# Overlapping the second output-norm reduction with the sparse prompt attention, using separate scratch buffers

A Trainium2 kernel in raw Bass, reviewed for correctness before it was run.

## The reference

~~~python
import math
import jax, jax.numpy as jnp
from jax import lax
import numpy as np
D_MODEL = 2048
BATCH = 1
SEQ = 256
DEPTH = 1
DEC_BATCH = 8
DEC_SEQ = 16
PAST_LEN = 128
CHUNK = 64
Q_BLOCK = 128
SPARSE_Q_BLOCK = CHUNK
MLA_HEADS = D_MODEL // 256
MLA_NOPE = 128
MLA_ROPE = 64
MLA_V = 128
KV_LORA = 512
DSA_HEADS = D_MODEL // 256
DSA_HEAD_DIM = 128
IDX_HEADS = 16
IDX_DIM = 64
TOPK_MAX = 256
N_BUCKETS = 32
MAX_DISTANCE = 128
ROPE_THETA = 10000.0
EPS = 1e-6
WIDTH_A = MLA_HEADS * MLA_V
WIDTH_B = DSA_HEADS * DSA_HEAD_DIM
MIX_WIDTH = WIDTH_A + WIDTH_B
IN_SPLITS = (MLA_HEADS * (MLA_NOPE + MLA_ROPE), KV_LORA, MLA_ROPE, WIDTH_A,
             WIDTH_B, WIDTH_B, WIDTH_B, IDX_HEADS * IDX_DIM, IDX_DIM, IDX_HEADS, WIDTH_B)
IN_WIDTH = sum(IN_SPLITS)
kernel_name = "hybrid_mla_dsa_streaming_step"
def rmsnorm(x, gain):
    xf = x.astype(jnp.float32)
    y = xf * lax.rsqrt(jnp.mean(xf * xf, axis=-1, keepdims=True) + EPS)
    return (y * gain.astype(jnp.float32)).astype(x.dtype)
def rope(x, pos):
    half = x.shape[-1] // 2
    freqs = jnp.power(ROPE_THETA, -jnp.arange(half, dtype=jnp.float32) / half)
    ang = pos.astype(jnp.float32)[:, None] * freqs
    ang = ang.reshape(ang.shape[0], *([1] * (x.ndim - 3)), half)
    cos, sin = jnp.cos(ang).astype(x.dtype), jnp.sin(ang).astype(x.dtype)
    x1, x2 = x[..., :half], x[..., half:]
    return jnp.concatenate([x1 * cos - x2 * sin, x2 * cos + x1 * sin], axis=-1)
def rel_bucket(rel):
    nb = N_BUCKETS // 2
    max_exact = nb // 2
    n = jnp.abs(rel)
    nf = jnp.maximum(n, 1).astype(jnp.float32)
    large = max_exact + (jnp.log(nf / max_exact) / math.log(MAX_DISTANCE / max_exact)
                         * (nb - max_exact)).astype(jnp.int32)
    large = jnp.minimum(large, nb - 1)
    return jnp.where(rel > 0, nb, 0) + jnp.where(n < max_exact, n, large)
def chunk_mask(q_pos, k_pos):
    return (k_pos[None, :] // CHUNK) <= (q_pos[:, None] // CHUNK)
def sweep(fn, q_args, q_pos, block):
    T = q_pos.shape[0]
    if T % block != 0:
        return fn(q_args, q_pos)
    nb = T // block
    def to_blocks(a):
        return jnp.moveaxis(a.reshape(a.shape[0], nb, block, *a.shape[2:]), 1, 0)
    out = lax.map(lambda args: fn(args[0], args[1]),
                  (tuple(to_blocks(a) for a in q_args), q_pos.reshape(nb, block)))
    out = jnp.moveaxis(out, 0, 1)
    return out.reshape(out.shape[0], T, *out.shape[3:])
def mla_attend(q_lat, q_rope, ckv, krope, q_pos, k_pos):
    s = (jnp.einsum('bthc,bsc->bhts', q_lat, ckv, preferred_element_type=jnp.float32)
         + jnp.einsum('bthr,bsr->bhts', q_rope, krope, preferred_element_type=jnp.float32))
    s = s * (MLA_NOPE + MLA_ROPE) ** -0.5
    s = jnp.where(chunk_mask(q_pos, k_pos), s, -jnp.inf)
    p = jax.nn.softmax(s, axis=-1).astype(ckv.dtype)
    return jnp.einsum('bhts,bsc->bthc', p, ckv)
def dsa_attend(q, q_idx, w_idx, q_pos, k, v, k_idx, rel_bias):
    S = k.shape[1]
    topk = min(TOPK_MAX, S // 4)
    k_pos = jnp.arange(S, dtype=jnp.int32)
    dots = jnp.einsum('btge,bse->btgs', q_idx, k_idx, preferred_element_type=jnp.float32) * IDX_DIM ** -0.5
    score = jnp.einsum('btgs,btg->bts', jax.nn.relu(dots), w_idx.astype(jnp.float32))
    score = jnp.where(chunk_mask(q_pos, k_pos)[None], score, -jnp.inf)
    top_val, sel = lax.top_k(score, topk)
    valid = jnp.isfinite(top_val)
    gather = jax.vmap(lambda a, i: a[i])
    k_sel = gather(k, sel)
    v_sel = gather(v, sel)
    bias = rel_bias[rel_bucket(sel - q_pos[None, :, None])]
    s = (jnp.einsum('bthd,btkhd->bhtk', q, k_sel, preferred_element_type=jnp.float32) * DSA_HEAD_DIM ** -0.5
         + jnp.moveaxis(bias, -1, 1).astype(jnp.float32))
    s = jnp.where(valid[:, None], s, -jnp.inf)
    p = jax.nn.softmax(s, axis=-1).astype(v.dtype)
    return jnp.einsum('bhtk,btkhd->bthd', p, v_sel)
def mixer_layer(x, c, pos, past, w_ada, b_ada, ln_gain, w_in, kv_gain, w_uk, w_uv, rel_bias,
                out_gain_a, out_gain_b, w_out):
    B, T = x.shape[0], x.shape[1]
    mod = jnp.einsum('bd,de->be', jax.nn.silu(c), w_ada) + b_ada
    shift, scale, gate = jnp.split(mod, 3, axis=-1)
    h = rmsnorm(x, ln_gain) * (1 + scale[:, None]) + shift[:, None]
    proj = jnp.einsum('btd,de->bte', h, w_in)
    split_at = np.cumsum(IN_SPLITS)[:-1].tolist()
    q_a, ckv, krope, g_a, q_b, k_b, v_b, q_i, k_i, w_i, g_b = jnp.split(proj, split_at, axis=-1)
    q_a = q_a.reshape(B, T, MLA_HEADS, MLA_NOPE + MLA_ROPE)
    q_rope = rope(q_a[..., MLA_NOPE:], pos)
    q_lat = jnp.einsum('bthn,hnc->bthc', q_a[..., :MLA_NOPE], w_uk)
    ckv = rmsnorm(ckv, kv_gain)
    krope = rope(krope, pos)
    q_b = q_b.reshape(B, T, DSA_HEADS, DSA_HEAD_DIM)
    k_b = k_b.reshape(B, T, DSA_HEADS, DSA_HEAD_DIM)
    v_b = v_b.reshape(B, T, DSA_HEADS, DSA_HEAD_DIM)
    q_i = q_i.reshape(B, T, IDX_HEADS, IDX_DIM)
    w_i = w_i * IDX_HEADS ** -0.5
    new_rows = (ckv, krope, k_b, v_b, k_i)
    if past is None:
        keys = new_rows
    else:
        keys = tuple(jnp.concatenate([p, n], axis=1) for p, n in zip(past, new_rows))
    all_ckv, all_krope, all_k, all_v, all_ki = keys
    k_pos = jnp.arange(all_ckv.shape[1], dtype=jnp.int32)
    o_lat = sweep(lambda qs, qp: mla_attend(qs[0], qs[1], all_ckv, all_krope, qp, k_pos),
                  (q_lat, q_rope), pos, Q_BLOCK)
    o_a = jnp.einsum('bthc,hvc->bthv', o_lat, w_uv).reshape(B, T, WIDTH_A)
    o_b = sweep(lambda qs, qp: dsa_attend(qs[0], qs[1], qs[2], qp, all_k, all_v, all_ki, rel_bias),
                (q_b, q_i, w_i), pos, SPARSE_Q_BLOCK).reshape(B, T, WIDTH_B)
    y = jnp.concatenate([rmsnorm(o_a, out_gain_a) * jax.nn.silu(g_a),
                         rmsnorm(o_b, out_gain_b) * jax.nn.silu(g_b)], axis=-1)
    out = jnp.einsum('bte,ed->btd', y, w_out)
    return x + gate[:, None] * out, new_rows
def setup_inputs(seed: int = 0) -> dict:
    key = jax.random.key(seed)
    ks = jax.random.split(key, 24)
    nrm = lambda k, shape, s=1.0: jax.random.normal(k, shape, jnp.float32) * s
    return {
        "x_prompt": nrm(ks[0], (BATCH, SEQ, D_MODEL)),
        "x_sample": nrm(ks[1], (DEC_BATCH, DEC_SEQ, D_MODEL)),
        "cache_mla_ckv": nrm(ks[2], (DEPTH, DEC_BATCH, PAST_LEN, KV_LORA)),
        "cache_mla_krope": nrm(ks[3], (DEPTH, DEC_BATCH, PAST_LEN, MLA_ROPE)),
        "cache_dsa_k": nrm(ks[4], (DEPTH, DEC_BATCH, PAST_LEN, DSA_HEADS, DSA_HEAD_DIM)),
        "cache_dsa_v": nrm(ks[5], (DEPTH, DEC_BATCH, PAST_LEN, DSA_HEADS, DSA_HEAD_DIM)),
        "cache_idx_k": nrm(ks[6], (DEPTH, DEC_BATCH, PAST_LEN, IDX_DIM)),
        "c_prompt": nrm(ks[7], (BATCH, D_MODEL)),
        "c_sample": nrm(ks[8], (DEC_BATCH, D_MODEL)),
        "w_ada": nrm(ks[9], (DEPTH, D_MODEL, 3 * D_MODEL), 0.5 * D_MODEL ** -0.5),
        "b_ada": nrm(ks[10], (DEPTH, 3 * D_MODEL), 0.02),
        "ln_gain": 1.0 + nrm(ks[11], (DEPTH, D_MODEL), 0.02),
        "w_in": nrm(ks[12], (DEPTH, D_MODEL, IN_WIDTH), D_MODEL ** -0.5),
        "mla_kv_gain": 1.0 + nrm(ks[13], (DEPTH, KV_LORA), 0.02),
        "w_uk": nrm(ks[14], (DEPTH, MLA_HEADS, MLA_NOPE, KV_LORA), KV_LORA ** -0.5),
        "w_uv": nrm(ks[15], (DEPTH, MLA_HEADS, MLA_V, KV_LORA), KV_LORA ** -0.5),
        "rel_bias": nrm(ks[16], (N_BUCKETS, DSA_HEADS), 0.5),
        "out_gain_a": 1.0 + nrm(ks[17], (DEPTH, WIDTH_A), 0.02),
        "out_gain_b": 1.0 + nrm(ks[18], (DEPTH, WIDTH_B), 0.02),
        "w_out": nrm(ks[19], (DEPTH, MIX_WIDTH, D_MODEL), MIX_WIDTH ** -0.5),
        "final_gain": 1.0 + nrm(ks[20], (D_MODEL,), 0.02),
    }
def reference(x_prompt, x_sample, cache_mla_ckv, cache_mla_krope, cache_dsa_k, cache_dsa_v, cache_idx_k,
              c_prompt, c_sample, w_ada, b_ada, ln_gain, w_in, mla_kv_gain, w_uk, w_uv, rel_bias,
              out_gain_a, out_gain_b, w_out, final_gain):
    pos_p = jnp.arange(x_prompt.shape[1], dtype=jnp.int32)
    pos_s = cache_mla_ckv.shape[2] + jnp.arange(x_sample.shape[1], dtype=jnp.int32)
    xp, xs = x_prompt, x_sample
    rows_p, rows_s = [], []
    for l in range(DEPTH):
        lw = (w_ada[l], b_ada[l], ln_gain[l], w_in[l], mla_kv_gain[l], w_uk[l], w_uv[l], rel_bias,
              out_gain_a[l], out_gain_b[l], w_out[l])
        xp, rp = mixer_layer(xp, c_prompt, pos_p, None, *lw)
        past = (cache_mla_ckv[l], cache_mla_krope[l], cache_dsa_k[l], cache_dsa_v[l], cache_idx_k[l])
        xs, rs = mixer_layer(xs, c_sample, pos_s, past, *lw)
        rows_p.append(rp)
        rows_s.append(rs)
    y_prompt = rmsnorm(xp, final_gain)
    y_sample = rmsnorm(xs, final_gain)
    ckv_p = jnp.stack([r[0] for r in rows_p])
    krope_p = jnp.stack([r[1] for r in rows_p])
    k_p = jnp.stack([r[2] for r in rows_p])
    v_p = jnp.stack([r[3] for r in rows_p])
    idxk_p = jnp.stack([r[4] for r in rows_p])
    ckv_s = jnp.stack([r[0] for r in rows_s])
    krope_s = jnp.stack([r[1] for r in rows_s])
    k_s = jnp.stack([r[2] for r in rows_s])
    v_s = jnp.stack([r[3] for r in rows_s])
    idxk_s = jnp.stack([r[4] for r in rows_s])
    return (y_prompt, y_sample, ckv_p, krope_p, k_p, v_p, idxk_p, ckv_s, krope_s, k_s, v_s, idxk_s)
_drawn_inputs = setup_inputs
def setup_inputs(seed=0):
    import zlib
    import numpy as np
    out = dict(_drawn_inputs(seed))
    spreads = {}
    factors = {'mla_kv_gain': 7.98,
     'out_gain_a': 156.158,
     'out_gain_b': 162.162,
     'final_gain': 23.331,
     'cache_mla_ckv': 8.0,
     'cache_mla_krope': 8.0}
    for name, (base, spread) in spreads.items():
        noise = np.random.default_rng([zlib.crc32(name.encode()), seed]).standard_normal(out[name].shape)
        drawn = base * np.exp(spread * noise) if base else spread * noise
        out[name] = __import__('jax').numpy.asarray(drawn.astype(out[name].dtype))
    for name, factor in factors.items():
        out[name] = (out[name] * factor).astype(out[name].dtype)
    return out
~~~

## The kernel before

This version passed the check below.

Parts that the change does not touch are left out, as marked.

~~~python
from contextlib import ExitStack
import numpy as np
import concourse.bass as bass
from concourse import mybir
F32 = mybir.dt.float32
F32R = mybir.dt.float32r
ALU = mybir.AluOpType
ACT = mybir.ActivationFunctionType
AX = mybir.AxisListType
P = 128
D = 2048
KT = D // P
NT = 3
TOK = NT * P
SEQ, DB, DS, PAST = 256, 8, 16, 128
HEADS, HD, ROPE, LORA = 8, 128, 64, 512
CB = LORA // P
IH, IE = 16, 64
NKEY = PAST + DS
CHUNK = 64
EPS = 1e-6
TOPK_P, TOPK_S = min(256, SEQ // 4), min(256, NKEY // 4)
PAD_S = -TOPK_S % 8
NEG = -float(2.0 ** 100)
TAKEN = -3.0e38
BIG = 3.0e38
MLA_SCALE = float(HD + ROPE) ** -0.5
DSA_SCALE = float(HD) ** -0.5
IDX_SCALE = float(IE) ** -0.5 * float(IH) ** -0.5
NDELTA = 2 * SEQ
QA0, CKV0, KR0, GA0 = 0, 1536, 2048, 2112
QB0, KB0, VB0, QI0, KI0, WI0, GB0 = 3136, 4160, 5184, 6208, 7232, 7296, 7312
RAW, SPLIT = 8, 4
LEAD = SPLIT - 1
UCOL = 1024
NPB = 5
GL = 4
MQ = 4
# ... lines 39 to 49 left out
CHUNKS = chunks()
CHUNK_OF = {ch[:2]: c for c, ch in enumerate(CHUNKS)}
TAIL = 3
# ... lines 53 to 79 left out
UNITS = units()
FIRST_UNIT = {ch[:2]: UNITS.index((c, 0)) for c, ch in enumerate(CHUNKS)}
WHOLE = ("ada", "gate")
SPLIT_UNITS = [u for u, (c, _) in enumerate(UNITS) if CHUNKS[c][0] not in WHOLE]
SPLIT_OF = {u: n for n, u in enumerate(SPLIT_UNITS)}
GB3_UNITS = [UNITS.index((CHUNK_OF["gb", 3], k)) for k in range(KT // 4)]
LAST_UNIT = {ch[:2]: UNITS.index((c, KT // ch[2] - 1)) for c, ch in enumerate(CHUNKS)}
# ... lines 87 to 106 left out
BANKS, BEFORE = banks()
STEP_BANKS = {
# ... lines 109 to 114 left out
ROUNDS = [(2, 0, 3), (2, 3, 2)] + [(1, 3 * n, 3) for n in range(2)] + [(1, 6, 2)]
ROUNDS += [(0, 3 * n, 3) for n in range(2)] + [(0, 6, 2)]
def plan():
# ... lines 118 to 189 left out
    u += 2
    assert u < LAST_UNIT["qi", 0]
    run(u, "osq", 8)
    put(u + 8, ("ysq", 0))
    run(u + 6, "kic", 2)
    u = max(u + 9, LAST_UNIT["ga", 3] + 2)
    for i in range(8):
        put(max(u + i - 3, u - 1), ("ld_g", i))
        put(u + i, ("y", i))
    assert u + 8 < FIRST_UNIT["qb", 0]
    u = LAST_UNIT["qi", 3] + 1
    for i in range(9):
        if i:
# ... lines 203 to 213 left out
    put(u + 4, ("kl", 2))
    u = max(u + len(ROUNDS), LAST_UNIT["qb", 3] + 1)
    put(u - 1, ("ld_kc", 0))
    put(u, ("ks", 0), ("ld_kc", 1))
    u += 1
    for n in range(DB + 3):
        for kind, lag in (("dsoT", 3), ("dsp", 1), ("dso", 2), ("ds", 0), ("ks", -1)):
            if 0 <= n - lag < DB and (kind, n - lag) != ("ks", 0):
                put(u + n, (kind, n - lag))
        if 2 <= n + 2 < DB:
            put(u + n, ("ld_kc", n + 2))
        if n == DB - 2:
            put(u + n, ("ld_hankel", 0))
        if n < DB:
            put(u + n, ("ld_vc", n))
    u += DB
    put(u, ("ld_v", 0))
    run(u + 3, "dsn", 2)
    for h in range(HEADS + 2):
        for kind, lag in (("dp", 0), ("dt", 1), ("dv", 2)):
            if 0 <= h - lag < HEADS:
                put(u + h, (kind, h - lag))
    u += HEADS + 2
    put(u + 1, ("ld_res", 0))
    for i in range(8):
        put(u + 1 + i // 2, ("osq", 8 + i))
    put(u + 6, ("ysq", 1))
    for i in range(8):
        v = max(u + 7 + i // 2, LAST_UNIT["gb", i // 2] + (6 if i >= 6 else 2))
        put(v - 2 - (i >= 6), ("ld_g", 8 + i))
        put(v, ("y", 8 + i))
    w0 = FIRST_UNIT["wo", 0]
    assert v < w0 + 4
    for i in range(8):
        put(GB3_UNITS[i // 4] + 1 + i % 4 // 2, ("yh", i))
    for i in range(8):
        put(w0 + 1 + i // 2, ("yh", 8 + i))
    put(w0, ("ld_gate", 0))
    put(w0, ("ld_fgain", 0))
    return rows
PLAN = plan()
def uses():
    count, table = {"S": 0, "T": 0, "O": 0}, {}
    for row in PLAN:
        for kind, i in row:
            for bank in STEP_BANKS.get(kind, ""):
                if kind == "iacc" and i:
                    table[kind, i, bank] = table[kind, i - 1, bank]
                    continue
                table[kind, i, bank] = count[bank]
                count[bank] += 1
    return table
USES = uses()
# ... lines 267 to 304 left out
def program(nc, i, o, ctx):
# ... lines 306 to 336 left out
    def at(name, kib, shape, dt=F32):
        off = u0 + int(kib * 1024)
        assert off + 4 * int(np.prod(shape[1:])) <= 229344, name
        return nc.alloc_sbuf_tensor_at(name, shape, dt, offset=off)
    wuvT = at("wuvT", 0, [P, CB, HEADS * HD])
    x_sb = at("x_sb", 16, [P, NT, D])
    xsT = at("xsT", 40, [P, KT, TOK])
    c_rows = at("c_rows", 80, [P, 2, P])
    xdiag = at("xdiag", 82, [P, NT, P])
# ... lines 346 to 366 left out
    knT = at("knT", 46, [P, HEADS, SEQ])
    vm = at("vm", 54, [P, 2, HEADS * HD])
    wuk = at("wuk", 62, [P, 2, LORA])
    wukT = at("wukT", 66, [P, 2, CB, HD])
    probs = at("probs", 70, [P, 2, 3 * P])
    probsT = at("probsT", 73, [P, 2, 3 * P])
    stage = at("stage", 76, [P, NT, 512])
    o_aT = at("o_aT", 82, [P, HEADS, TOK])
    krc = at("krc", 68, [P, DB, ROPE])
    krcT = at("krcT", 28, [P, DB, NKEY])
    qlT = at("qlT", 46, [P, CB, DB, P])
    ckvc = at("ckvc", 16, [P, 4, LORA])
    cnew = at("cnew", 24, [P, 2, LORA])
    ckvcT = at("ckvcT", 62, [P, 2, CB, NKEY])
    wsel = at("wsel", 0, [P, DB, 2, P])
    kic = at("kic", 8, [P, DB, 2, IE])
    kicT = at("kicT", 28, [P, DB, NKEY])
    q_iT = at("q_iT", 16, [P, HEADS, SEQ])
    q_isT = at("q_isT", 24, [P, DB, HEADS, DS])
    idx = at("idx", 33, [P, NT, SEQ])
    work = at("work", 36, [P, NT, SEQ])
    nsel = at("nsel", 39, [P, NT, SEQ])
    mx8 = at("mx8", 42, [P, 8])
    rl = at("rl", 58, [P, 512])
    rls = at("rls", 60, [P, 2, NKEY])
    osq = at("osq", 62, [P, 2, TOK])
    ysum = at("ysum", 65, [P, TOK])
    rstd_y = at("rstd_y", 65, [P, TOK])
    gl = at("gl", 66.5, [P, GL, TOK])
    q_bT = at("q_bT", 46, [P, HEADS, TOK])
    kT = at("kT", 0, [P, HEADS, TOK])
    kload = at("kload", 62, [P, 2, HEADS * HD])
    hankel = at("hankel", 62, [P, HEADS, SEQ])
    vp = at("vp", 28, [P, 2, HEADS * HD])
    o_bT = at("o_bT", 16, [P, HEADS, TOK])
    kcT = at("kcT", 28, [P, HEADS, NKEY])
    vc = at("vc", 42, [P, HEADS * HD])
    vs = at("vs", 12, [P, HEADS * HD])
    dsoS = at("dsoS", 94, [P, 2 * P])
    znew = at("znew", 33, [P, DB, P])
    pnew = [at("pnew0", 37, [P, HEADS // 2, P]),
            nc.alloc_sbuf_tensor_at("pnew1", [P, HEADS // 2, P], F32, offset=cossin_at)]
    qbd = at("qbd", 58, [P, HEADS, 2 * DS])
    res = at("res", 28, [P, NT, D])
    gateB = at("gateB", 0, [P, 2, D])
    fgain = at("fgain", 73, [P, D])
    gtmp = at("gtmp", 52, [P, NT, 512])
    sqf = at("sqf", 62, [P, 512])
    ps = [nc.alloc_psum_tensor(f"proj{n}", [P, 512], F32) for n in range(NPB)]
    bank = {n: nc.alloc_psum_tensor(f"bank{n}", [P, 512], F32) for n in "STO"}
    ps += [bank["O"], bank["S"]]
    bias_d = nc.dram_tensor("bias_scratch", [HEADS, NDELTA], F32).ap()
    wi_d = nc.dram_tensor("wi_scratch", [P, IH], F32).ap()
    gate_d = nc.dram_tensor("ada_gate_scratch", [9, D], F32).ap()
    g_d = nc.dram_tensor("gate_scratch", [16, P, TOK], F32).ap()
    sems = {}
    def sem(name):
        if name not in sems:
            sems[name] = ctx.enter_context(nc.semaphore(name))
# ... lines 426 to 472 left out
    def filled(eng, kind, n, b=None):
        b = b or STEP_BANKS[kind][-1]
        eng.wait_ge(full[b], USES[kind, n, b] + 1)
    def emptied(eng, kind, n, b=None):
        b = b or STEP_BANKS[kind][-1]
        eng.wait_ge(free[b], USES[kind, n, b] + 1)
# ... lines 479 to 490 left out
    def _(sp):
        sp.dma_start(c_rows[:, 0, :], i["c_sample"].rearrange("j (k p) -> (j k) p", p=P)).then_inc(sem("c_in"), 16)
        sp.dma_start(c_rows[0:KT, 1, :], i["c_prompt"].rearrange("j (k p) -> (j k) p", p=P)).then_inc(sem("c_in"), 16)
        sp.dma_start(eye[:], i["c_eye"]).then_inc(sem("eye_in"), 16)
        for u, (c, k) in enumerate(UNITS):
# ... lines 496 to 515 left out
    def _(pool):
        pool.memset(ones[:], 1.0).then_inc(sem("ones_set"), 1)
        def load(dst, src, name):
            pool.dma_start(dst, src).then_inc(sem(name), 16)
# ... lines 520 to 598 left out
        def ld_g(n):
# ... lines 600 to 603 left out
            if n == 8:
                filled(pool, "dt", HEADS - 1)
            stored(pool, "ga" if n < 8 else "gb", n // 2 % 4)
            load(gl[:, n % GL, :], g_d[n], f"gl_in{n % GL}")
        def ld_k(t):
# ... lines 609 to 613 left out
            load(kload[:, t % 2, :], out_rows["kb"][0][:, t] if t < 2 else out_rows["kb"][1], f"kload_in{t % 2}")
        def ld_hankel(_):
            filled(pool, "ks", DB - 1)
            load(hankel[:], bass.AP(bias_d.tensor, 0, [[1, P], [NDELTA, HEADS], [1, SEQ]]), "hankel_in")
        def ld_v(_):
            stored(pool, "vb", 1)
            filled(pool, "ds", DB - 1)
            filled(pool, "dsp", DB - 1)
            load(vp[:], out_rows["vb"][0], "vp_in")
        def ld_kc(b):
            n = NT + b
            filled(pool, *(("kl", n - 2) if n - 2 < NT else ("ks", n - 2 - NT)))
            load(kload[:, n % 2, :], i["cache_dsa_k"][0, b].rearrange("s h d -> s (h d)"), f"kload_in{n % 2}")
        def ld_vc(b):
            if b == 0:
                stored(pool, "vb", 1)
                pool.wait_ge(sem("nsel_ready"), NT)
                filled(pool, "is", DB - 1)
                load(vs[:], out_rows["vb"][1], "vs_in")
            else:
                filled(pool, "dso", b - 1)
            load(vc[:], i["cache_dsa_v"][0, b].rearrange("s h d -> s (h d)"), "vc_in")
        def ld_res(_):
            filled(pool, "dv", HEADS - 1)
            load(res[:, 0:2, :], x_rows[0], "res_in")
            load(res[:, 2, :], x_rows[1], "res_in")
        def ld_gate(_):
            filled(pool, "dv", HEADS - 1)
            filled(pool, "dsn", 1)
            pool.wait_ge(gate_out, 16 * 8)
            load(gateB[:, 0, :], bass.AP(gate_d.tensor, 0, [[0, P], [1, D]]), "gateB_in")
            for b in range(DB):
                load(gateB[DS * b:DS * (b + 1), 1, :], bass.AP(gate_d.tensor, D * (b + 1), [[0, DS], [1, D]]), "gateB_in")
        def ld_fgain(_):
            stored(pool, "gb", 3)
            load(fgain[:], bass.AP(i["final_gain"].tensor, 0, [[0, P], [1, D]]), "fgain_in")
        steps = {f.__name__: f for f in (ld_x, ld_small, ld_const, ld_hankel, bias, bias_rd, ckn, rk, ld_uv,
                                         ld_uk, ld_krc, ld_ck, ld_cn,
                                         ld_kic, ld_g, ld_k, ld_v, ld_kc, ld_vc, ld_res, ld_gate, ld_fgain)}
        for u, (c, k) in enumerate(UNITS):
            kind, j = CHUNKS[c][:2]
            if last_unit(u) and (kind, j) in staged_count:
                moved(pool, kind, j)
                if kind in ("kb", "vb"):
                    cols = slice(512 * j, 512 * (j + 1))
                    pool.dma_start(out_rows[kind][0][:, :, cols], stage[:, 0:2, :]).then_inc(staged_out, 16)
                    pool.dma_start(out_rows[kind][1][:, cols], stage[:, 2, :]).then_inc(staged_out, 16)
                else:
                    n = 2 * j + (8 if kind == "gb" else 0)
                    pool.dma_start(g_d[n:n + 2].rearrange("n p t -> p n t"),
                                   stage[:, 0:2, 0:TOK]).then_inc(staged_out, 16)
# ... lines 665 to 669 left out
            for name, n in PLAN[u]:
                if name in steps:
                    steps[name](n)
        stored(pool, "gb", 3)
        pool.wait_ge(gate_out, 16 * 8)
        pool.wait_ge(sem("ckv_out"), 32)
        pool.wait_ge(sem("kr_out"), 64)
    @block.scalar
    def _(act):
        chain = sem("act_chain")
        links = [0]
        def link(ins):
            links[0] += 1
            ins.then_inc(chain, 1)
            act.wait_ge(chain, links[0])
        def copy(out, in_, scale=1.0, func=ACT.Copy, **kw):
            return nc.scalar.activation(out, in_, func, scale=scale, **kw)
        def split(u):
            c, k = UNITS[u]
# ... lines 689 to 731 left out
        def gains(n):
            filled(act, "gains", n, "S")
            copy(gcol[:], bank["S"][:, 0:64]).then_inc(free["S"], 1)
        def bias(n):
            filled(act, "bias", n, "O")
# ... lines 737 to 743 left out
        def xr(_):
            act.wait_ge(sem("xms"), 1)
            nc.scalar.activation(stat[:, 12:15], stat[:, 8:11], ACT.Sqrt).then_inc(sem("xrms"), 1)
        def xT(n):
            filled(act, "xT", n, "T")
# ... lines 749 to 757 left out
        def ckn(_):
# ... lines 759 to 764 left out
            act.wait_ge(sem("cms"), 1)
            nc.scalar.activation(stat[:, 24:27], stat[:, 20:23], ACT.Sqrt).then_inc(sem("crms"), 1)
        def ckT(t):
            filled(act, "ckT", t, "T")
# ... lines 769 to 778 left out
        def qrT_(t):
            filled(act, "qrT", t, "T")
            copy(qrT[:, :, P * t:P * (t + 1)], bank["T"][:].rearrange("p (k q) -> p k q", q=P),
                 scale=MLA_SCALE).then_inc(free["T"], 1)
        def qrsT_(n):
            for g, b in enumerate("TO"):
# ... lines 785 to 824 left out
        def ss(b):
            sample_exp("ss", b)
        def ds(b):
            sample_exp("ds", b)
        def sp(b):
            filled(act, "sp", b, "S")
            copy(probsT[:, b % 2, 0:P], bank["S"][:, P:2 * P])
            copy(probsT[0:DS, b % 2, P:2 * P], bank["S"][0:DS, 2 * P:3 * P]).then_inc(free["S"], 1)
        def dsp(b):
            filled(act, "dsp", b, "S")
            copy(probsT[:, b % 2, 0:P], bank["S"][:, P:2 * P])
            for n in range(2):
                ins = copy(pnew[n][:, :, DS * b:DS * (b + 1)],
                           bank["S"][:, 2 * P + 64 * n:2 * P + 64 * (n + 1)].rearrange("p (h t) -> p h t", t=DS))
            ins.then_inc(free["S"], 1)
        def dso(b):
            filled(act, "dso", b, "O")
            if b:
                filled(act, "dsoT", b - 1)
            copy(dsoS[:], bank["O"][:, 0:2 * P]).then_inc(free["O"], 1)
        def osq_(n):
            src = o_aT if n < 8 else o_bT
            if n == 0:
                emptied(act, "oa", 1)
            if n == 8:
                emptied(act, "dv", HEADS - 1)
                emptied(act, "dsn", 1)
            if n % 8 >= 2:
                act.wait_ge(sem("sq_summed"), 7 * (n // 8) + max(n % 8 - 2, 1))
            nc.scalar.activation(osq[:, n % 2, :], src[:, n % 8, :], ACT.Square).then_inc(sem("osq_ready"), 1)
        def ysq(g):
            filled(act, "ysq", g)
            nc.scalar.activation(rstd_y[:], bank["O"][:, 0:TOK], ACT.Sqrt, scale=1.0 / (HEADS * HD),
                                 bias=stat[:, 62:63]).then_inc(free["O"], 1)
        def y(n):
            act.wait_ge(sem(f"gl_in{n % GL}"), 16 * (n // GL + 1))
            nc.scalar.activation(gl[:, n % GL, :], gl[:, n % GL, :], ACT.Silu).then_inc(sem("gl_silu"), 1)
        def yh(n):
            if n % 4 == 0:
                act.wait_ge(unit_used, GB3_UNITS[n // 4] + 1)
            act.wait_ge(sem("y_done"), n + 1)
            src = o_aT if n < 8 else o_bT
            copy(hT_hi[:, n, :], src[:, n % 8, :]).then_inc(sem("hT_hi_ready"), 1)
        def kic_(n):
            filled(act, "kic", n, "T")
            copy(kicT[:, 4 * n:4 * n + 4, 0:P],
                 bank["T"][:].rearrange("p (b s) -> p b s", s=P)).then_inc(free["T"], 1)
        def ip(n):
            filled(act, "ip", n, "S")
            if n:
                act.wait_ge(sem("ip_sum"), n)
            nc.scalar.activation(rl[:], bank["S"][:], ACT.Relu).then_inc(free["S"], 1)
        def is_(b):
            filled(act, "is", b, "T")
            if b:
                act.wait_ge(sem("iacc_pe"), b)
            nc.scalar.activation(rls[:].rearrange("p a s -> p (a s)"), bank["T"][:, 0:2 * NKEY],
# ... lines 882 to 891 left out
        steps = {"gains": gains, "bias": bias, "xsq": xsq, "xr": xr, "xT": xT, "h": h, "ckn": ckn, "ckT": ckT,
                 "kiT": kiT_,
                 "qrT": qrT_, "qrsT": qrsT_, "vm": vm_, "mp": mp, "mt": mt, "krc": krc_, "st": st, "ss": ss, "sp": sp,
                 "osq": osq_, "ysq": ysq, "y": y, "yh": yh, "kic": kic_, "ip": ip, "is": is_, "kl": kl, "dp": dp,
                 "dt": dt,
                 "ks": ks, "ds": ds, "dsp": dsp, "dso": dso}
        def y_lo(t):
            act.wait_ge(sem("frstd"), t + 1)
            copy(res[:, t, 0:D // 2], res[:, t, 0:D // 2], scale=stat[:, 48 + t:49 + t]).then_inc(sem("y_lo"), 1)
        act.wait_ge(sem("stat_set"), 1)
        copy(stat[:, 63:64], stat[:, 61:62], func=ACT.Silu)
        act.wait_ge(sem("cT_pe"), 1)
        act.wait_ge(sem("cs_zero"), 1)
        copy(cs[:, :, 1:9].rearrange("p k j -> p j k"), bank["S"][:, 0:P].rearrange("p (j k) -> p j k", k=KT),
             func=ACT.Silu)
        copy(cs[:, :, 0], bank["S"][:, P:P + KT], func=ACT.Silu).then_inc(sem("cs_ready"), 1)
        for u in range(LEAD):
            split(u)
# ... lines 910 to 937 left out
    def _(dve):
        chain = sem("dve_chain")
        links = [0]
        def link(ins):
            links[0] += 1
            ins.then_inc(chain, 1)
            dve.wait_ge(chain, links[0])
        V = nc.vector
# ... lines 946 to 960 left out
        def xr(_):
            dve.wait_ge(sem("xsq"), NT)
            sums = stat[:, 0:6].rearrange("p (t g) -> p t g", g=2)
            link(V.tensor_reduce(stat[:, 8:11], sums, AX.X, ALU.add))
            V.tensor_scalar(stat[:, 8:11], stat[:, 8:11], 1.0 / D, EPS, ALU.mult, ALU.add).then_inc(sem("xms"), 1)
            dve.wait_ge(sem("xrms"), 1)
            link(V.reciprocal(stat[:, 12:15], stat[:, 12:15]))
# ... lines 968 to 970 left out
        def uvT(h_):
            filled(dve, "uvT", h_, "S")
            V.tensor_copy(wuvT[:, :, HD * h_:HD * (h_ + 1)],
                          bank["S"][:].rearrange("p (k v) -> p k v", v=HD)).then_inc(free["S"], 1)
        def modT_(n):
            filled(dve, "modT", n)
# ... lines 977 to 987 left out
        def h(kt):
# ... lines 989 to 992 left out
            V.tensor_tensor(smp, smp, modT[:, 0, kt, 1:9].unsqueeze(2).broadcast_to([P, DB, DS]),
                            ALU.add).then_inc(sem("h_ready"), 1)
        def hl(kt):
            dve.wait_ge(sem("hT_hi_ready"), kt + 1)
            V.tensor_tensor(hT_lo[:, kt, :], xsT[:, kt, :], hT_hi[:, kt, :].bitcast(F32),
                            ALU.subtract).then_inc(sem("hT_ready"), 1)
        def ckn(_):
            dve.wait_ge(sem("csq"), NT)
            V.tensor_scalar(stat[:, 20:23], stat[:, 16:19], 1.0 / LORA, EPS, ALU.mult, ALU.add).then_inc(sem("cms"), 1)
            dve.wait_ge(sem("crms"), 1)
            link(V.reciprocal(stat[:, 24:27], stat[:, 24:27]))
# ... lines 1004 to 1037 left out
        def ukT(h_):
            filled(dve, "ukT", h_, "T")
            V.tensor_copy(wukT[:, h_ % 2], bank["T"][:].rearrange("p (k n) -> p k n", n=HD)).then_inc(free["T"], 1)
        def kn(h_):
            filled(dve, "kn", h_, "O")
# ... lines 1043 to 1064 left out
        def mv(h_):
            filled(dve, "mv", h_, "O")
            V.tensor_copy(o_aT[:, h_, 0:SEQ], bank["O"][:, 0:SEQ]).then_inc(free["O"], 1)
        def dv(h_):
            filled(dve, "dv", h_, "O")
            V.tensor_copy(o_bT[:, h_, 0:SEQ], bank["O"][:, 0:SEQ]).then_inc(free["O"], 1)
        def ql(h_):
# ... lines 1072 to 1087 left out
        def sample_max(kind, b):
            filled(dve, kind, b, "S")
            e = b % 2
            V.tensor_reduce(stat[:, 32 + 2 * e:33 + 2 * e], bank["S"][:, 0:NKEY], AX.X, ALU.max,
                            negate=True).then_inc(sem(kind + "_max"), 1)
            dve.wait_ge(free["S"], USES[kind, b, "S"] + 1)
            link(V.reciprocal(stat[:, 44 + 2 * e:45 + 2 * e], stat[:, 36 + 2 * e:37 + 2 * e]))
            scale = stat[:, 44 + 2 * e:45 + 2 * e]
            if kind == "ss":
                V.tensor_scalar(probs[:, e, 0:NKEY], probs[:, e, 0:NKEY], scale, None,
                                ALU.mult).then_inc(sem("ss_probs"), 1)
            else:
                V.tensor_scalar(probs[:, e, 0:P], probs[:, e, 0:P], scale, None, ALU.mult)
                V.tensor_scalar(znew[:, b, DS * b:DS * (b + 1)], probs[:, e, P:NKEY], scale, None,
                                ALU.mult).then_inc(sem("ds_probs"), 1)
        def ss(b):
            sample_max("ss", b)
        def ds(b):
            sample_max("ds", b)
        def so(b):
            filled(dve, "so", b, "O")
            V.tensor_copy(qlT[:, :, b, :], bank["O"][:].rearrange("p (k q) -> p k q", k=CB)).then_inc(free["O"], 1)
        def oa(n):
            filled(dve, "oa", n, "O")
            V.tensor_copy(o_aT[:, 4 * n:4 * n + 4, SEQ:TOK],
                          bank["O"][:].rearrange("p (h q) -> p h q", q=P)).then_inc(free["O"], 1)
        def osq_(n):
            dve.wait_ge(sem("osq_ready"), n + 1)
            if n % 8:
                V.tensor_tensor(ysum[:], osq[:, 0, :] if n % 8 == 1 else ysum[:], osq[:, n % 2, :],
                                ALU.add).then_inc(sem("sq_summed"), 1)
                dve.wait_ge(sem("sq_summed"), 7 * (n // 8) + n % 8)
        def ysq(g):
            emptied(dve, "ysq", g)
            link(V.reciprocal(rstd_y[:], rstd_y[:]))
        def y(n):
            src = o_aT if n < 8 else o_bT
            blk = src[:, n % 8, :]
            link(V.scalar_tensor_tensor(out=blk, in0=blk, scalar=gcol[:, KT + n:KT + n + 1], in1=rstd_y[:],
                                        op0=ALU.mult, op1=ALU.mult))
            dve.wait_ge(sem("gl_silu"), n + 1)
            V.tensor_tensor(blk, blk, gl[:, n % GL, :], ALU.mult).then_inc(sem("y_done"), 1)
        def yh(n):
            src = o_aT if n < 8 else o_bT
            dve.wait_ge(sem("hT_hi_ready"), KT + n + 1)
            V.tensor_tensor(hT_lo[:, n, :], src[:, n % 8, :], hT_hi[:, n, :].bitcast(F32),
                            ALU.subtract).then_inc(sem("hT_ready"), 1)
        def wsel_(_):
            dve.wait_ge(sem("wsel_zero"), 1)
            dve.wait_ge(sem("wcol_in"), 16 * HEADS)
            for b in range(DB):
                for a in range(2):
                    ins = V.tensor_scalar(wsel[:, b, a, DS * b:DS * (b + 1)], diag[:], wcol[:, b, a:a + 1], None,
                                          ALU.mult)
            ins.then_inc(sem("wsel_ready"), 1)
        def kic_(n):
            if n == 0:
                V.tensor_copy(kicT[:, :, P:NKEY],
                              kiT[:, SEQ:TOK].rearrange("p (b t) -> p b t", t=DS)).then_inc(sem("kic_new"), 1)
        def ip(n):
            if n == 0:
                V.tensor_copy(idx[:, 0, 0:P], negmask[:, 0:P])
                link(V.tensor_copy(idx[:, 1, :], negmask[:, P:3 * P]))
            dve.wait_ge(free["S"], USES["ip", n, "S"] + 1)
            t, per, w = (1, 2, SEQ) if n < 8 else (0, 4, P)
            for q, g in enumerate(index_heads(n)):
                ins = V.scalar_tensor_tensor(out=idx[:, t, 0:w], in0=rl[:, w * q:w * (q + 1)],
                                             scalar=wis[:, t, g:g + 1], in1=idx[:, t, 0:w],
                                             op0=ALU.mult, op1=ALU.add)
                if q < per - 1:
                    link(ins)
            ins.then_inc(sem("ip_sum"), 1)
            dve.wait_ge(sem("ip_sum"), n + 1)
        def iacc(b):
            if b == DB - 1:
                filled(dve, "iacc", b, "O")
                link(V.memset(idx[:, 2, NKEY:NKEY + PAD_S], BIG))
                V.tensor_copy(idx[:, 2, 0:NKEY], bank["O"][:, 0:NKEY]).then_inc(free["O"], 1)
                emptied(dve, "iacc", b)
        def tk(n):
            t, r0, nr = ROUNDS[n]
            w = {0: P, 1: SEQ, 2: NKEY + PAD_S}[t]
            total = (TOPK_P if t < 2 else TOPK_S + PAD_S) // 8
            for r in range(r0, r0 + nr):
                src, dst = (idx, work) if r % 2 == 0 else (work, idx)
                link(V.max(mx8[:], src[:, t, 0:w]))
                link(V.match_replace(dst[:, t, 0:w], mx8[:], src[:, t, 0:w], TAKEN))
            if r0 + nr == total:
                V.tensor_scalar(nsel[:, t, 0:w], dst[:, t, 0:w], -2.0e38, NEG, ALU.is_ge,
                                ALU.mult).then_inc(sem("nsel_ready"), 1)
# ... lines 1178 to 1181 left out
        def ks(b):
            if b == 0:
                emptied(dve, "iacc", DB - 1)
                dve.wait_ge(sem("ip_sum"), 12)
                moved(dve, "qb", 3)
# ... lines 1187 to 1202 left out
        def dsn(n):
            emptied(dve, "dsoT", DB - 1)
            filled(dve, "dsn", n)
            out = o_bT[:, 4 * n:4 * n + 4, SEQ:TOK]
            V.tensor_tensor(out, out, bank["O"][:].rearrange("p (h q) -> p h q", q=P), ALU.add).then_inc(free["O"], 1)
        steps = {"h": h, "hl": hl, "dsn": dsn, "xsq": xsq, "xr": xr, "uvT": uvT, "modT": modT_, "ckn": ckn, "rk": rk, "rq": rq,
                 "ukT": ukT,
# ... lines 1210 to 1216 left out
        def last_norm(t):
            dve.wait_ge(sem("frms"), t + 1)
            rstd = stat[:, 48 + t:49 + t]
            V.reciprocal(rstd, stat[:, 56 + t:57 + t]).then_inc(sem("frstd"), 1)
            dve.wait_ge(sem("frstd"), t + 1)
            V.scalar_tensor_tensor(out=res[:, t, 1536:D], in0=res[:, t, 1536:D], scalar=rstd, in1=fgain[:, 1536:D],
# ... lines 1223 to 1227 left out
        for u, (c, k) in enumerate(UNITS):
# ... lines 1229 to 1231 left out
            if last_unit(u) and kind == "gate":
                dve.wait_ge(unit_used, u + 1)
                dve.wait_ge(sem("gate_b_in"), 64)
                V.tensor_tensor(modA[:, j, :], ps[4][:, 0:256], modA[:, j, :], ALU.add).then_inc(proj_free[4], 1)
            for name, n in PLAN[u]:
                if name in steps:
# ... lines 1238 to 1240 left out
            if kind == "wo":
# ... lines 1242 to 1246 left out
                for t, b in enumerate(BANKS[c]):
# ... lines 1248 to 1254 left out
                    V.tensor_tensor(res[:, t, cols], res[:, t, cols], gtmp[:, t, :],
                                    ALU.add).then_inc(sem("res_ready"), 1)
                    if j == 3 and t:
                        last_norm(t - 1)
# ... lines 1259 to 1264 left out
                if j == 2:
                    link(V.tensor_reduce(stat[:, 52:55], ssq_y[:, :, 0:3], AX.X, ALU.add))
                    V.tensor_scalar(stat[:, 52:55], stat[:, 52:55], 1.0 / D, EPS, ALU.mult,
                                    ALU.add).then_inc(sem("fms"), 1)
        last_norm(NT - 1)
    @block.tensor
    def _(pe):
# ... lines 1272 to 1276 left out
        def products(u):
# ... lines 1278 to 1289 left out
            if (kind, j) in (("kb", 0), ("ga", 0)) or kind == "wo":
                pe.wait_ge(sem("hT_ready"), per * (k + 1) + (KT if kind == "wo" else 0))
            if kind in WHOLE:
                pe.wait_ge(raw_loaded[u % RAW], landed[u])
# ... lines 1294 to 1325 left out
        def bias(n):
            mm(take("bias", n, "O")[0:HEADS, :], relb[0:32, :], onehot[0:32, :], start=True,
               stop=True).then_inc(full["O"], 1)
        def xT(n):
            t, g = n % NT, n // NT
# ... lines 1331 to 1401 left out
        def prompt_values(kind, probs_kind, h_, v):
# ... lines 1403 to 1406 left out
            mm(out[:, P:SEQ], v[:, 1, cols], probsT[:, h_ % 2, SEQ:3 * P], start=False,
               stop=True).then_inc(full["O"], 1)
        def mp(h_):
            if h_ == 0:
# ... lines 1411 to 1423 left out
        def ql(h_):
# ... lines 1425 to 1427 left out
            for q in range(CB):
                ins = mm(out[:, P * q:P * (q + 1)], wuk[:, n % 2, P * q:P * (q + 1)], qnT[:, h_, SEQ:TOK], start=True,
                         stop=True)
            ins.then_inc(full["O"], 1)
        def krc_(n):
# ... lines 1433 to 1443 left out
        def ss(b):
# ... lines 1445 to 1450 left out
            for q in range(CB):
                mm(out[:, 0:NKEY], qlT[:, q, b, :], ckvcT[:, b % 2, q, :], start=q == 0, stop=False)
            mm(out[:, 0:NKEY], qrsT[:, b].rearrange("p h t -> p (h t)"), krcT[:, b, :], start=False,
               stop=True).then_inc(full["S"], 1)
        def sp(b):
            pe.wait_ge(sem("ss_probs"), b + 1)
            out = take("sp", b, "S")
            tr(out[:, P:2 * P], probs[:, b % 2, 0:P], eye[:])
            tr(out[0:DS, 2 * P:3 * P], probs[:, b % 2, P:NKEY], eye[:]).then_inc(full["S"], 1)
        def so(b):
            pe.wait_ge(free["S"], USES["sp", b, "S"] + 1)
            pe.wait_ge(sem(f"cnew_in{b % 2}"), 16 * (b // 2 + 1))
            out = take("so", b, "O")
            for q in range(CB):
                cols = slice(P * q, P * (q + 1))
                mm(out[:, cols], ckvc[:, b % 4, cols], probsT[:, b % 2, 0:P], start=True, stop=False)
                ins = mm(out[:, cols], cnew[:, b % 2, cols], probsT[:, b % 2, P:2 * P], start=False, stop=True)
            ins.then_inc(full["O"], 1)
        def oa(n):
            out = take("oa", n, "O")
            for q4 in range(4):
                h_ = 4 * n + q4
                for q in range(CB):
                    ins = mm(out[:, P * q4:P * (q4 + 1)], wuvT[:, q, HD * h_:HD * (h_ + 1)],
                             qlT[:, q, :, DS * h_:DS * (h_ + 1)], start=q == 0, stop=q == CB - 1)
            ins.then_inc(full["O"], 1)
        def ysq(g):
            pe.wait_ge(sem("sq_summed"), 7 * (g + 1))
            mm(take("ysq", g, "O")[:, 0:TOK], ones[:], ysum[:], start=True, stop=True).then_inc(full["O"], 1)
        def kic_(n):
            pe.wait_ge(sem("kic_in"), 32)
            out = take("kic", n, "T")
            for q in range(4):
                ins = tr(out[:, P * q:P * (q + 1)], kic[:, 4 * n + q].rearrange("p a e -> p (a e)"), eye[:])
            ins.then_inc(full["T"], 1)
        def ip(n):
            out = take("ip", n, "S")
            if n == 0:
                for j in range(4):
                    moved(pe, "qi", j)
            t, per, w = (1, 2, SEQ) if n < 8 else (0, 4, P)
            for q, g in enumerate(index_heads(n)):
                r = slice(IE * (g % 2), IE * (g % 2 + 1))
                ins = mm(out[:, w * q:w * (q + 1)], q_iT[r, g // 2, P * t:P * (t + 1)], kiT[r, 0:w], start=True,
                         stop=True)
            ins.then_inc(full["S"], 1)
        def is_(b):
            out = take("is", b, "T")
            if b == 0:
                pe.wait_ge(sem("kic_new"), 1)
                pe.wait_ge(free["T"], USES["kic", 1, "T"] + 1)
            for a in range(2):
                r = slice(IE * a, IE * (a + 1))
                if a:
                    ins.then_inc(sem("is_even"), 1)
                    pe.wait_ge(sem("is_even"), b + 1)
                ins = mm(out[:, NKEY * a:NKEY * (a + 1)], q_isT[r, b].rearrange("p h t -> p (h t)"), kicT[r, b, :],
                         start=True, stop=True)
            ins.then_inc(full["T"], 1)
        def iacc(b):
# ... lines 1511 to 1514 left out
            for a in range(2):
                ins = mm(bank["O"][:, 0:NKEY], wsel[:, b, a, :], rls[:, a, :], start=b == a == 0,
                         stop=b == DB - 1 and a == 1)
            ins.then_inc(full["O"] if b == DB - 1 else sem("iacc_pe"), 1)
        def keys_T(kind, n, slot):
            pe.wait_ge(sem(f"kload_in{slot % 2}"), 16 * (slot // 2 + 1))
            for g, b in enumerate("TO"):
                out = take(kind, n, b)
                for q in range(4):
                    h_ = 4 * g + q
                    ins = tr(out[:, P * q:P * (q + 1)], kload[:, slot % 2, HD * h_:HD * (h_ + 1)], eye[:])
                ins.then_inc(full[b], 1)
        def kl(t):
# ... lines 1528 to 1542 left out
        def dt(h_):
            prompt_T("dt", "dp", h_)
        def dv(h_):
            if h_ == 0:
                pe.wait_ge(sem("vp_in"), 16)
# ... lines 1548 to 1567 left out
        def dsp(b):
# ... lines 1569 to 1571 left out
            tr(out[:, 2 * P:3 * P], znew[:, b, :], eye[:]).then_inc(full["S"], 1)
        def dso(b):
            emptied(pe, "dsp", b)
            pe.wait_ge(sem("vc_in"), 16 * (b + 1))
# ... lines 1576 to 1603 left out
        tr(bank["S"][:, 0:P], c_rows[:, 0, :], eye[:])
        tr(bank["S"][:, P:P + KT], c_rows[0:KT, 1, :], eye[0:KT, 0:KT]).then_inc(sem("cT_pe"), 1)
        pe.wait_ge(sem("cs_ready"), 1)
        pe.wait_ge(sem("ones_set"), 1)
# ... lines 1608 to 1612 left out
_INS = ["x_prompt", "x_sample", "cache_mla_ckv", "cache_mla_krope", "cache_dsa_k", "cache_dsa_v", "cache_idx_k",
        "c_prompt", "c_sample", "w_ada", "b_ada", "ln_gain", "w_in", "mla_kv_gain", "w_uk", "w_uv", "rel_bias",
        "out_gain_a", "out_gain_b", "w_out", "final_gain"]
_OUTS = [("y_p", (1, SEQ, D)), ("y_s", (DB, DS, D)),
# ... lines 1617 to 1620 left out
def kernel(**inputs):
# ... lines 1622 to 1632 left out
    for name in ins:
        a = arrays[f"in_{name}"]
        ins[name] = nc.dram_tensor(f"in_{name}", a.shape, mybir.dt.from_np(a.dtype), kind="ExternalInput").ap()
    for name, shape in _OUTS:
        outs[name] = nc.dram_tensor(f"out_{name}", shape, F32, kind="ExternalOutput").ap()
# ... lines 1638 to 1641 left out
~~~

## The change

The squares and sum for the second group of heads (`o_bT`) used to begin only after the last `dv` step, because their scratch shared addresses with `hankel`. The change gives that group its own squares, sum and reciprocal-root buffers at 42 and 59 KiB. Each head from the third on is squared one row after its `dv` result lands, and `ysq`, the gate loads and the `y` steps, except those of the last two heads, are pulled five rows earlier. Waits are added so that the new scratch follows the last read of `vc` and precedes the load of `res`.

~~~diff
--- before.py
+++ after.py
@@ -235,12 +235,12 @@
                 put(u + h, (kind, h - lag))
     u += HEADS + 2
     put(u + 1, ("ld_res", 0))
     for i in range(8):
-        put(u + 1 + i // 2, ("osq", 8 + i))
-    put(u + 6, ("ysq", 1))
+        put(max(u - 7 + i, u - 5), ("osq", 8 + i))
+    put(u + 1, ("ysq", 1))
     for i in range(8):
-        v = max(u + 7 + i // 2, LAST_UNIT["gb", i // 2] + (6 if i >= 6 else 2))
+        v = max(u + 2 + i // 2, LAST_UNIT["gb", i // 2] + (6 if i >= 6 else 2))
         put(v - 2 - (i >= 6), ("ld_g", 8 + i))
         put(v, ("y", 8 + i))
     w0 = FIRST_UNIT["wo", 0]
     assert v < w0 + 4
@@ -392,8 +392,11 @@
     osq = at("osq", 62, [P, 2, TOK])
     ysum = at("ysum", 65, [P, TOK])
     rstd_y = at("rstd_y", 65, [P, TOK])
     gl = at("gl", 66.5, [P, GL, TOK])
+    osqs = [osq, at("osq_b", 42, [P, 2, TOK])]
+    ysums = [ysum, at("ysum_b", 59, [P, TOK])]
+    rstds = [rstd_y, at("rstd_y_b", 59, [P, TOK])]
     q_bT = at("q_bT", 46, [P, HEADS, TOK])
     kT = at("kT", 0, [P, HEADS, TOK])
     kload = at("kload", 62, [P, 2, HEADS * HD])
     hankel = at("hankel", 62, [P, HEADS, SEQ])
@@ -634,8 +637,9 @@
                 filled(pool, "dso", b - 1)
             load(vc[:], i["cache_dsa_v"][0, b].rearrange("s h d -> s (h d)"), "vc_in")
         def ld_res(_):
             filled(pool, "dv", HEADS - 1)
+            pool.wait_ge(sem("sq_summed"), 14)
             load(res[:, 0:2, :], x_rows[0], "res_in")
             load(res[:, 2, :], x_rows[1], "res_in")
         def ld_gate(_):
             filled(pool, "dv", HEADS - 1)
@@ -845,17 +849,19 @@
         def osq_(n):
             src = o_aT if n < 8 else o_bT
             if n == 0:
                 emptied(act, "oa", 1)
+            if n >= 8:
+                emptied(act, "dv", n - 8)
             if n == 8:
-                emptied(act, "dv", HEADS - 1)
                 emptied(act, "dsn", 1)
+                filled(act, "dso", DB - 1)
             if n % 8 >= 2:
                 act.wait_ge(sem("sq_summed"), 7 * (n // 8) + max(n % 8 - 2, 1))
-            nc.scalar.activation(osq[:, n % 2, :], src[:, n % 8, :], ACT.Square).then_inc(sem("osq_ready"), 1)
+            nc.scalar.activation(osqs[n // 8][:, n % 2, :], src[:, n % 8, :], ACT.Square).then_inc(sem("osq_ready"), 1)
         def ysq(g):
             filled(act, "ysq", g)
-            nc.scalar.activation(rstd_y[:], bank["O"][:, 0:TOK], ACT.Sqrt, scale=1.0 / (HEADS * HD),
+            nc.scalar.activation(rstds[g][:], bank["O"][:, 0:TOK], ACT.Sqrt, scale=1.0 / (HEADS * HD),
                                  bias=stat[:, 62:63]).then_inc(free["O"], 1)
         def y(n):
             act.wait_ge(sem(f"gl_in{n % GL}"), 16 * (n // GL + 1))
             nc.scalar.activation(gl[:, n % GL, :], gl[:, n % GL, :], ACT.Silu).then_inc(sem("gl_silu"), 1)
@@ -1113,18 +1119,18 @@
                           bank["O"][:].rearrange("p (h q) -> p h q", q=P)).then_inc(free["O"], 1)
         def osq_(n):
             dve.wait_ge(sem("osq_ready"), n + 1)
             if n % 8:
-                V.tensor_tensor(ysum[:], osq[:, 0, :] if n % 8 == 1 else ysum[:], osq[:, n % 2, :],
-                                ALU.add).then_inc(sem("sq_summed"), 1)
+                sq, total = osqs[n // 8], ysums[n // 8]
+                V.tensor_tensor(total[:], sq[:, 0, :] if n % 8 == 1 else total[:], sq[:, n % 2, :], ALU.add).then_inc(sem("sq_summed"), 1)
                 dve.wait_ge(sem("sq_summed"), 7 * (n // 8) + n % 8)
         def ysq(g):
             emptied(dve, "ysq", g)
-            link(V.reciprocal(rstd_y[:], rstd_y[:]))
+            link(V.reciprocal(rstds[g][:], rstds[g][:]))
         def y(n):
             src = o_aT if n < 8 else o_bT
             blk = src[:, n % 8, :]
-            link(V.scalar_tensor_tensor(out=blk, in0=blk, scalar=gcol[:, KT + n:KT + n + 1], in1=rstd_y[:],
+            link(V.scalar_tensor_tensor(out=blk, in0=blk, scalar=gcol[:, KT + n:KT + n + 1], in1=rstds[n // 8][:],
                                         op0=ALU.mult, op1=ALU.mult))
             dve.wait_ge(sem("gl_silu"), n + 1)
             V.tensor_tensor(blk, blk, gl[:, n % GL, :], ALU.mult).then_inc(sem("y_done"), 1)
         def yh(n):
@@ -1475,9 +1481,9 @@
                              qlT[:, q, :, DS * h_:DS * (h_ + 1)], start=q == 0, stop=q == CB - 1)
             ins.then_inc(full["O"], 1)
         def ysq(g):
             pe.wait_ge(sem("sq_summed"), 7 * (g + 1))
-            mm(take("ysq", g, "O")[:, 0:TOK], ones[:], ysum[:], start=True, stop=True).then_inc(full["O"], 1)
+            mm(take("ysq", g, "O")[:, 0:TOK], ones[:], ysums[g][:], start=True, stop=True).then_inc(full["O"], 1)
         def kic_(n):
             pe.wait_ge(sem("kic_in"), 32)
             out = take("kic", n, "T")
             for q in range(4):
~~~

## The check

The check is the build for the chip, then a run in the instruction-level simulator with its race detector on. The run must end, and the outputs must be finite and agree with the reference within bounds. The ways it can end:

A. it passes
B. a data race: two accesses to the same memory (SBUF, PSUM or DRAM) that nothing orders, a PSUM bank conflict among them
C. a semaphore race: a wait that different increments can meet, or an increment or clear that is not ordered with a wait and can change what the wait sees
D. deadlock or hang: instructions wait on each other for ever, whether the build finds the cycle, the simulator stops, or the run times out
E. NaN or inf turns up in an output or on the way
F. wrong values: finite, but they differ from the reference by more than the check allows
G. a read of memory that was never written or still holds another tile's data, or an access out of bounds
H. the build refuses the kernel: no space, an operand or instruction that the hardware rules do not allow, or a check of the builder such as low-precision accumulation
I. the chip stops the program with an error

## The review, before the run

**Addresses (KiB from `u0`).**
- `osq_b` is [P,2,384] fp32 = 3 KiB, 42–45.
- `ysum_b` and `rstd_y_b` are 1.5 KiB each, both 59–60.5.
- Neighbours at 42–45 include `vc` 42–46, `mx8` at 42 and `res` 28–52.
- Neighbours at 59–60.5 include `rl` 58–60 and `rls` 60–61.1. `qbd` ends at 59, `q_bT` at 58 and `kload`/`hankel` start at 62.

**`osq_b` over `vc`.** PE reads `vc` in `dso`. ACT takes `filled(act, "dso", DB - 1)` at n == 8, the same event that `ld_vc` trusts for reuse. `mx8` is older: `nsel_ready` gates the first `vc` load. Safe.

**`osq_b` under `res`.** This is the riskiest overlap, since `dv` 7 being filled no longer covers the squares. `ld_res` now has `pool.wait_ge(sem("sq_summed"), 14)`. DVE increments `sq_summed` 7 times per group, so 14 is the last sum, and DVE saw `osq_ready` first. ACT's writes and DVE's reads both precede the DMA.

**`ysum_b` over `rl`/`rls`.** DVE itself consumes `rl` in `ip`. DVE's `iacc(7)` waits for the filled bank, so PE has finished reading `rls`. Both precede the `ks` phase. `rstd_y_b` aliases `ysum_b` as the old pair did: ACT writes it only after `filled(act, "ysq", g)`, when PE has read the sum.

**Slot reuse in `osq_b`.** The wait is 7 + max(n%8−2, 1). n = 10 needs 8, the sum that reads slots 0 and 1. n = 15 needs 12, the sum of n = 13. Correct.

**`o_bT` readiness.** The prompt columns of head n−8 are covered by `emptied(act, "dv", n - 8)`. The sample columns of all heads are covered by `emptied(act, "dsn", 1)`, which follows `dsn` 0 in bank O order. The in-place `y` follows `ysq`, hence every square.

**Row order.** With u after the increment, `dv` h sits in row u−8+h and `dsn` in u−7 and u−6. Squares 8, 9 and 10 sit in u−5, then one per row to 15 in u. `ysq` 1 and `ld_res` are in u+1. Every new wait points to an earlier place in the plan. The ACT/DVE exchange inside row u−5 (square 10 waits for sum 8, which follows `dv` 3) needs only PE work of that row or earlier. Weight splits run `LEAD` = 3 rows ahead, so no cycle forms.

**Bank O.** `ysq` 1 still follows `dv` 7, and `USES` is recomputed from the new plan. `free["O"]` remains serialized by `take`, so the new waits have one meaning. No new semaphore is created.

**Gate loads.** `ld_g` 8 moves to row u at the earliest. Its `filled(pool, "dt", HEADS - 1)` covers `probs` (70–73) and, through `dp` 7, `hankel` (62–70), both under `gl` (66.5–72.5). It never precedes `LAST_UNIT["gb", 0]`, and `stored` still guards it. The stagger against `y` matches the old one. If the u terms bind, `ld_g` 14 is in u+2 while the `y` 10 that should free its slot is in u+3. That `y` needs only `ld_g` 10, from u+1, and no `g_d` store remains after `LAST_UNIT["gb", 3]`, so it drains. v never grows, so `assert v < w0 + 4` still holds.

**Numerics and shapes.** The arithmetic and summing order are unchanged. `osqs[n // 8]`, `ysums[n // 8]` and `rstds[n // 8]` index 1 for n = 8–15. Slot 0 and slot 1 are written before the first sum. All operands start at partition 0.

**Least trust.** The space at 59–60.5 during the sparse phase deserves the least, because some allocations are left out. They sit in the list among the early-phase buffers, and `vm` (54–62) and `qlT` (46–62) sweep these addresses afterwards, so a persistent hidden tenant is implausible. The hidden slot wait of `ld_g` comes next.

Chances: A 87%, B 5%, C 1%, D 3%, E 0.5%, F 2%, G 1%, H 0.5%, I 0%.
Forecast: A.

## The result

The version passed the check. It also gave the right result on a Trainium2 chip.

## An earlier try

An earlier version of this change failed with a data race:

~~~text
RaceCondition: Single-core race (core 0)
WRITE(res_143) without proper synchronization with prior op READ(osq_b_126) which is DVE instruction #729, but this WRITE is only synchronized with DVE instructions through #728. The current op is SDMA packets on SWDGE queue 0 (qPoolDynamic) engines 0,1,2,3,4,5,6,7,8,9,10,11,12,13,14,15 (#136 on engine 0).
Prior Instruction I-3657 : DVE TensorTensor wait:S[osq_ready]>=14 out=[dt.float32@ysum_b_127_set:[[384, 128], [1, 384]]] in=[dt.float32@ysum_b_127_set:[[384, 128], [1, 384]], dt.float32@osq_b_126_set+384:[[768, 128], [1, 384]]] op=AluOpType.add  update:S[sq_summed]++1
Current Instruction I-1054 :  PL DMACopy wait:S[bank_O_full]>=71 out=[dt.float32@res_143_set:[[6144, 128], [2048, 2], [1, 2048]]] in=[dt.float32@in_x_prompt_set:[[2048, 128], [262144, 2], [1, 2048]]] queue=qPoolDynamic mode=Copy oob_is_err=True cce_op=AluOpType.bypass single_packet=False ant_dge_precooked=False  update:S[res_in]+=16
~~~

From that version to this one:

~~~diff
--- before.py
+++ after.py
@@ -632,18 +632,19 @@
                 stored(pool, "vb", 1)
                 pool.wait_ge(sem("nsel_ready"), NT)
                 filled(pool, "is", DB - 1)
                 load(vs[:], out_rows["vb"][1], "vs_in")
             else:
                 filled(pool, "dso", b - 1)
             load(vc[:], i["cache_dsa_v"][0, b].rearrange("s h d -> s (h d)"), "vc_in")
         def ld_res(_):
             filled(pool, "dv", HEADS - 1)
+            pool.wait_ge(sem("sq_summed"), 14)
             load(res[:, 0:2, :], x_rows[0], "res_in")
             load(res[:, 2, :], x_rows[1], "res_in")
         def ld_gate(_):
             filled(pool, "dv", HEADS - 1)
             filled(pool, "dsn", 1)
             pool.wait_ge(gate_out, 16 * 8)
             load(gateB[:, 0, :], bass.AP(gate_d.tensor, 0, [[0, P], [1, D]]), "gateB_in")
             for b in range(DB):
                 load(gateB[DS * b:DS * (b + 1), 1, :], bass.AP(gate_d.tensor, D * (b + 1), [[0, DS], [1, D]]), "gateB_in")
~~~

## Which parts matter

Each of these was run through the same check:

- the change without its part at lines 638 to 857 (from `load(res[:, 0:2, :], x_rows[0], "res_in")`) of the kernel before: deadlocked ("DeadlockException: Deadlock detected! / simulate(): machine quiescent with 21 timeline(s) still parked — deadlock: /   core 0 I-1044: parked on SemWait { wait: SyncWait { sync_type: semaphore, id: 111, ant_name: Some("proj_free0"), wait_mode: sem_ge_imm, wait_value: Some(14), wait_reg: None }, receive_overhead_ns: 8 }")
- the change without its part at lines 1117 to 1118 (from `V.tensor_tensor(ysum[:], osq[:, 0, :] if n % 8 == 1 else ysum[:], osq[`) of the kernel before: read memory that it had not written, or went out of bounds ("RuntimeError: Attempt to read data for sbuf tensor osq_122 (id: 79) accessed memory that's potentially conflicting with /   - hankel_132 (line 340, ")
- the change without its part at lines 1126 to 1479 (from `link(V.scalar_tensor_tensor(out=blk, in0=blk, scalar=gcol[:, KT + n:KT`) of the kernel before: read memory that it had not written, or went out of bounds ("RuntimeError: Attempt to read data for sbuf tensor ysum_123 (id: 80) accessed memory that's potentially conflicting with /   - hankel_132 (line 340, ")

## Why

Group-1 squares (n = 8–15) now begin while `dv` is still going, so three things must hold. The new buffers must not touch live neighbours, the waits must fit the new row order, and every user must move to the new buffers.

**`osq_b` (42–45 KiB) under `res` (28–52 KiB).** This place needed a new wait, and the earlier try decides it. With u the value after `u += HEADS + 2`, `dv` h sits in row u−8+h. `put(max(u - 7 + i, u - 5), ("osq", 8 + i))` puts square 13 in row u−2, after `dv` 6, square 14 in u−1 and square 15 in u.

`filled(pool, "dv", HEADS - 1)` means that PE finished `dv` 7. PE needs bank O free for that, so it implies DVE's copy of `dv` 6, but nothing later on DVE. The race report fits. The unordered read waits for `osq_ready` >= 14, which is n = 13 because the wait is `n + 1`, and it reads `osq_b` at +384, slot 1. The write was synchronized only through DVE #728. That #728 is the `dv` 6 copy is an inference.

`pool.wait_ge(sem("sq_summed"), 14)` closes the gap. Each group increments seven times, so 14 is reached only by the sum of n = 15. DVE runs its sums in order and has waited on `osq_ready` before each, so ACT's writes are covered too. A value of 12, the sum of n = 13, would leave the sums of 14 and 15 open (not run).

**ACT's readiness wait.** Square 8 now sits in row u−5. The run without lines 638 to 857 restores `emptied(act, "dv", HEADS - 1)` at n == 8. In code order, ACT then stands in row u−5 waiting for DVE's `dv` 7 copy, which lies in row u−1. DVE stands in row u−5 at `dve.wait_ge(sem("osq_ready"), n + 1)` with value 9, which only ACT's square 8 can raise. DVE never reaches row u−1. The `proj_free0` line shows one of 21 parked timelines, so it may be downstream of this cycle. `emptied(act, "dv", n - 8)` asks only for a copy from an earlier row. That bundle also removes the `ld_res` wait and ACT's use of the new buffers, so it does not test the lines singly.

**All users moved.** `hankel` covers 62–70 KiB and includes old `osq` (62–65) and old `ysum` (65–66.5).
- Without lines 1117 to 1118, DVE sums the old buffers while ACT fills `osqs[1]`. The simulator refuses the read of `osq_122` against `hankel_132`.
- Without lines 1126 to 1479, PE's `ysq` reads the old `ysum`, and the read of `ysum_123` is refused against `hankel_132`.

**`osq_b` over `vc` (42–46 KiB).** PE reads `vc` in `dso`. ACT calls `filled(act, "dso", DB - 1)` at square 8. ACT's own `dso` step makes a wait of this kind four rows earlier, so the new line may be redundant (not run).

**`ysum_b`/`rstd_y_b` (59–60.5 KiB).** `rl` and `rls` are finished before the sparse phase, `qbd` ends at 59, and `gtmp` (52–58) stays below. ACT overwrites the sum only after `filled(act, "ysq", g)`.

**Slots.** Square n, for n = 10–15, waits for 7 + max(n%8−2, 1). For n = 15 that is 12, the sum of n = 13, which read the same slot.

The evidence does not settle whether each ACT wait is needed on its own, nor how much slack the earlier `ld_g` rows have. Several allocations and step bodies are left out, so the free space at 59–60.5 rests on the printed list and on the pass.

## On a chip

This version also gave the right result on a Trainium2 chip, so nothing stays open for that run; a simulator pass alone would not prove hardware timing. One hazard of that kind is in the Trainium skill's page "VectorE: DVE Perf Modes", which says that back-to-back Vector instructions without a semaphore can read stale data; here each running sum is followed by `dve.wait_ge(sem("sq_summed"), ...)`. This rests on that page, the code and the stated result.

## The review in hindsight

The forecast of A was right. The deciding step was on `osq_b` under `res`: "This is the riskiest overlap, since `dv` 7 being filled no longer covers the squares", closed by `pool.wait_ge(sem("sq_summed"), 14)` with the count of 7 per group. The earlier try failed exactly there, without that wait.

The row count (squares 8, 9 and 10 in u−5, then one per row to 15 in u) also holds up, and it explains the deadlock of the run with the old `dv` 7 wait restored.

Two steps are thinner than they read. "Weight splits run `LEAD` = 3 rows ahead, so no cycle forms" is a short argument; the stronger one is that each new wait points to an earlier place in the plan, which the review also states. The neighbours listed for 59–60.5 omit `gtmp` (52–58), a later buffer worth checking because `rstd_y_b` stays live until the last `y`, at least six rows past `LAST_UNIT["gb", 3]`; the addresses are in fact disjoint.

## What to carry to other kernels

When a step is moved earlier or its scratch is moved, list every later buffer on the new addresses and check that its first write waits for the last read of the scratch; by itself, a wait on a matmul covers another engine only up to the work that the tensor engine had waited for by then. Check old waits against the new row order as well, because a wait for the last trip of a loop can deadlock once the waiting step sits inside that loop. When one buffer becomes two, follow every writer and reader on every engine; one left behind may read or overwrite bytes that now belong to another tensor.
